# A change to a kernel

A Trainium2 kernel in raw Bass. Each change is traced through the code before it is run; then its result is given, and at the end why.

## The inputs

From the reference program:

~~~python
D_MODEL = 1024
BATCH = 1
SEQ = 512
DEPTH = 1
MIX_WIDTH = D_MODEL
CONV_WIDTH = MIX_WIDTH // 2
CONV_GROUPS = 8
CONV_K = 3
RET_WIDTH = MIX_WIDTH - CONV_WIDTH
RET_HEADS = 4
RET_HEAD_DIM = RET_WIDTH // RET_HEADS
RET_CHUNK = 128
ROPE_BASE = 10000.0
D_FF = 4 * D_MODEL
NORM_EPS = 1e-6
IN_COLS = 3 * CONV_WIDTH + 4 * RET_WIDTH
HEAD_DIM = 64
N_FOX_HEADS = 8
N_DSA_HEADS = 8
N_IDX_HEADS = 4
IDX_DIM = 64
TOPK_MAX = 256
Q_BLOCK = 128
N_BUCKETS = 32
MAX_DISTANCE = 128
D_FF_2 = 4 * D_MODEL
EPS = 1e-6
FOX_W = N_FOX_HEADS * HEAD_DIM
DSA_W = N_DSA_HEADS * HEAD_DIM
SPLIT_SIZES = [
    FOX_W, FOX_W, FOX_W,
    N_FOX_HEADS,
    DSA_W, DSA_W, DSA_W,
    N_IDX_HEADS * IDX_DIM,
    IDX_DIM,
    N_IDX_HEADS,
    D_MODEL, D_MODEL,
]
D_IN = int(sum(SPLIT_SIZES))
SPLIT_POINTS = [int(v) for v in np.cumsum(SPLIT_SIZES)[:-1]]
_drawn_inputs = setup_inputs
def setup_inputs(seed=0):
    out = dict(first_inputs(seed))
    for name, value in second_inputs(seed + 1).items():
        if name != "x":
            out[name + "_2"] = value
    return out
def setup_inputs(seed=0):
    import zlib
    import numpy as np
    out = dict(_drawn_inputs(seed))
    spreads = {}
    factors = {'ret_norm_g': 2.887,
     'g_norm1_2': 5.156,
     'b_forget_2': 7.234,
     'g_norm2_2': 3.928,
     'g_final_2': 2.906}
    for name, (base, spread) in spreads.items():
        noise = np.random.default_rng([zlib.crc32(name.encode()), seed]).standard_normal(out[name].shape)
        drawn = base * np.exp(spread * noise) if base else spread * noise
        out[name] = __import__('jax').numpy.asarray(drawn.astype(out[name].dtype))
    for name, factor in factors.items():
        out[name] = (out[name] * factor).astype(out[name].dtype)
    return out
~~~

## The kernel

This version passes the check below. Parts that the changes do not touch are left out, as marked.

~~~python
from contextlib import ExitStack
import concourse.bass as bass
import numpy as np
from concourse import mybir
F32 = mybir.dt.float32
F32R = mybir.dt.float32r
BF16 = mybir.dt.bfloat16
ALU = mybir.AluOpType
ACT = mybir.ActivationFunctionType
P = 128
T = 512
NT = T // P
D = 1024
KC = D // P
QW = D // 2
NQ = QW // P
DFF = 4 * D
NF = DFF // D
HEADS = 8
HD = 64
IDX_HEADS = 4
# ... lines 22 to 25 left out
BUCKETS = 32
NREL = T + P
MASKED = -3.0e38
TAKEN = -3.4e38
SA, SB, TR, OU = 4, 5, 6, 7
# ... lines 31 to 34 left out
VECS = [("norm1_g", KC), ("conv_w", 3 * NQ), ("conv_norm_g", NQ), ("ret_norm_g", NQ), ("norm2_g", KC),
# ... lines 36 to 42 left out
NVEC = _n
NORMS = ["n1", "n2", "n3", "n4", "n5"]
# ... lines 45 to 47 left out
TAT = {}
# ... lines 49 to 53 left out
SMALL = TAT["sel8"]
def tables():
# ... lines 56 to 63 left out
    n = np.maximum(T - 1 - np.arange(NREL), 0)
    large = 16 + (np.log(np.maximum(n, 1) / 16.0) / np.log(8.0) * 16).astype(np.int64)
    bucket = np.where(n < 16, n, np.minimum(large, BUCKETS - 1))
    t[:BUCKETS, TAT["onehot"]:][:, :NREL] = bucket[None, :] == np.arange(BUCKETS)[:, None]
# ... lines 68 to 72 left out
    for h in range(NQ):
        gamma = 1.0 - 2.0 ** (-5.0 - h)
        diff = np.arange(T)[None, :] - r[:, None]
        t[:, TAT["decay"] + h * T:][:, :T] = np.where(diff >= 0, gamma ** np.maximum(diff, 0), 0.0) * P ** -0.5
# ... lines 77 to 84 stand in the diff
    if not isinstance(n, int) or n > 0:
        eng.wait_ge(sem, n)
class Stage:
    def __init__(self, before, n, k, dmas=()):
        self.base = [b + (before.n if before and s < before.k else 0)
                     for s, b in enumerate(before.base if before else [1] * SLOTS)]
        self.raws = [b + (16 * before.n * before.dmas[s] if before and s < before.k else 0)
                     for s, b in enumerate(before.raws if before else [0] * SLOTS)]
        self.n, self.k = n, k
        self.dmas = list(dmas) or [1] * SLOTS
# ... lines 95 to 98 left out
def build(nc, tab, x, norm1_g, w_in, conv_w, conv_norm_g, ret_norm_g, w_out, norm2_g, w_up, w_down,
# ... lines 100 to 107 left out
    st_out = Stage(st_conv, KC // 4, 4)
# ... lines 109 to 112 left out
    st_out2 = Stage(st_bra, KC // 4, 4)
# ... lines 114 to 116 left out
    with ctx:
        def sb(name, shape, dt=F32, where=ctx):
            return where.enter_context(nc.sbuf_tensor(name, shape, dt))
        sems = {}
        def sem(name):
            if name not in sems:
                sems[name] = ctx.enter_context(nc.semaphore(name))
            return sems[name]
        xres = sb("xres", [P, KC, T])
        u_hi, u_lo = sb("u_hi", [P, KC, T], F32R), sb("u_lo", [P, KC, T], F32R)
        y_hi, y_lo = sb("y_hi", [P, KC, T], F32R), sb("y_lo", [P, KC, T], F32R)
        raw = sb("raw", [P, SLOTS, KC * P])
        w_hi, w_lo = sb("w_hi", [P, SLOTS, KC * P], F32R), sb("w_lo", [P, SLOTS, KC * P], F32R)
        small = sb("small", [P, SMALL])
        ident = small[:, TAT["ident"]:TAT["ident"] + P]
        group64 = small[:, TAT["group64"]:TAT["group64"] + P]
        flip8 = small[:, TAT["flip8"]:TAT["flip8"] + P]
        identb, causalb = sb("identb", [P, P], BF16), sb("causalb", [P, P], BF16)
        ones = sb("ones", [P, P])
        epsc = sb("epsc", [P, 1])
        vec = sb("vec", [P, NVEC])
# ... lines 138 to 143 stand in the diff
        top8 = sb("top8", [P, 8])
        nt = sb("nt", [P, 3, T])
        nsq = sb("nsq", [P, 2, T])
        nrs = sb("nrs", [P, T])
# ... lines 148 to 150 left out
        xtok = sb("xtok", [P, NT, D], where=start)
        start.close()
        acc = sb("acc", [P, 6 * D], where=one)
# ... lines 154 to 166 left out
        vrow = sb("vrow", [NVEC, P], where=pre)
        oneh = sb("oneh", [BUCKETS, NREL], where=pre)
        rbias = sb("rbias", [BUCKETS, HEADS], where=pre)
        fbrow = sb("fbrow", [HEADS, NREL], where=pre)
# ... lines 171 to 175 left out
        m_hi, m_lo = sb("m_hi", [P, KC, T], F32R, where=two), sb("m_lo", [P, KC, T], F32R, where=two)
# ... lines 177 to 180 left out
        index = ExitStack()
# ... lines 182 to 188 left out
        last = ExitStack()
        otok = sb("otok", [P, 2, D], where=last)
        last.close()
        ps = ctx.enter_context(nc.psum_tensor("ps", [P, 8, T], F32))
# ... lines 193 to 199 left out
        def _(sp):
            def load(st, s, i, *pairs):
                if st.raws[s] == 0:
                    sp.wait_ge(sem("x_in0"), 16)
                else:
                    sp.wait_ge(raw_ready[s], st.raws[s])
                wait(sp, lo_ready[s], st.turn(s, i))
                dst = raw[:, s, :].rearrange("p (k m) -> p k m", k=KC)
                for cut, src in pairs:
                    sp.dma_start(cut(dst), src).then_inc(raw_ready[s], 16)
            def whole(dst):
                return dst
            def cols(w, at, n=P):
# ... lines 213 to 220 stand in the diff
            with sp.Fori(0, NQ) as j:
                for s, at in enumerate([W1_CC, W1_CH, W1_CB]):
                    load(st_conv, s, j, (whole, cols(w_in, at + j * P)))
            with sp.Fori(0, KC // 4) as i:
                for s in range(4):
                    load(st_out, s, i, (whole, cols(w_out, i * 4 * P + s * P)))
            def mlp(st, up, down, with_ada):
                with sp.Fori(0, NF) as q:
                    for d in range(2):
                        with sp.Fori(0, 2) as i:
                            for s in range(4):
                                if d == 0:
                                    src = cols(up, q * D + i * 4 * P + s * P)
# ... lines 234 to 238 left out
                                if with_ada and s % 2:
                                    b = s // 2
                                    sp.wait_ge(sem(f"ada_used{b}"), q * 4 + 2 * d + i + 1)
                                    sp.wait_ge(sem("mix_done"), 1)
# ... lines 243 to 253 left out
            sp.wait_ge(sem("ada_sum"), 1)
            sp.wait_ge(sem("brow_out"), 16)
            shifted = bass.AP(bias_rows.tensor, 0, [[1, P], [NREL, HEADS], [1, T]])
            sp.dma_start(ftab[:], shifted).then_inc(sem("shifted_in"), 16)
            sp.dma_start(sel8[:], tab[0:HEADS, TAT["sel8"]:TAT["sel8"] + HEADS * P]).then_inc(sem("sel8_in"), 16)
# ... lines 259 to 271 left out
            for i in range(NT):
                sp.wait_ge(sem("otok0"), i + 1)
                sp.wait_ge(sem("otok1"), i + 1)
                sp.dma_start(out[0, i * P:(i + 1) * P, :], otok[:, i % 2, :]).then_inc(sem(f"out{i % 2}"), 16)
            sp.wait_ge(sem("out0"), 32)
            sp.wait_ge(sem("out1"), 32)
        @block.gpsimd
        def _(pool):
            for s in range(SLOTS):
                pool.sem_inc(lo_ready[s], 1)
            pool.memset(ones[:], 1.0).then_inc(sem("const"), 1)
            pool.memset(epsc[:], EPS).then_inc(sem("const"), 1)
# ... lines 284 to 287 left out
            for st in (st_ret, st_conv, st_out, st_mlp, st_idx, st_att, st_bra, st_out2, st_mlp2):
# ... lines 289 to 291 left out
                else:
                    with pool.Fori(0, st.n) as i:
# ... lines 294 to 296 left out
        def _(pe):
            def unit(st, s, i, r_hi, r_lo, chunk_ready=None, part=(0, KC), cols=P, ks=range(KC), bank=None,
                     opens=True, closes=True):
                bank = s if bank is None else bank
                if opens:
# ... lines 302 to 308 stand in the diff
                    for w, r in ((w_hi, r_hi), (w_hi, r_lo), (w_lo, r_hi)):
                        last = pe.matmul(ps[0:cols, bank, :], w[:, s, c], r[:, k, :],
                                         start=(k == ks[0] and w is w_hi and r is r_hi),
                                         stop=(k == ks[-1] and w is w_lo))
# ... lines 313 to 349 stand in the diff
                last.then_inc(sem(dst_sem), 1)
            def ret_scores(p):
                pe.wait_ge(sem("qk_ready"), 2 * p + 2)
                for b in range(NT):
                    if b >= 2:
                        pe.wait_ge(sem("sdec_ready"), NT * p + b - 1)
                    pe.matmul(ps[:, SA + b % 2, 0:T - b * P], kf[:, b * P:(b + 1) * P], qf[:, b * P:T],
                              start=True, stop=True).then_inc(sem("ret_s"), 1)
            def ret_out(p):
                pe.wait_ge(sem("vtok_ready"), p + 1)
                for b in range(NT):
                    pe.wait_ge(sem("sdec_ready"), NT * p + b + 1)
                    last = pe.matmul(ps[:, OU, b * P:T], vtok[:, b, :], sdec[:, b, 0:T - b * P],
                                     start=(b == 0), stop=(b == NT - 1))
                last.then_inc(sem("ret_o"), 1)
            def ret_sum(p):
                pe.wait_ge(sem("osq_ready"), p + 1)
# ... lines 367 to 373 stand in the diff
                    unit(st_ret, 1, j, u_hi, u_lo)
                if p is not None:
                    ret_out(p)
                pe.wait_ge(sem("vf_ready"), j + 1)
                turn_v(vf, "vf_turned")
                unit(st_ret, 2, j, u_hi, u_lo)
                if p is not None:
                    ret_sum(p)
                unit(st_ret, 3, j, u_hi, u_lo)
# ... lines 383 to 385 left out
            with pe.Fori(1, NQ) as j:
                ret(j, j - 1)
            def conv_sum(p):
                pe.wait_ge(sem("csq_ready"), p + 1)
                pe.matmul(ps[:, SB, :], group64, nsq[:, 1, :], start=True, stop=True
                          ).then_inc(sem("conv_sum"), 1)
            unit(st_conv, 0, 0, u_hi, u_lo)
            ret_scores(NQ - 1)
            unit(st_conv, 1, 0, u_hi, u_lo)
            ret_out(NQ - 1)
            unit(st_conv, 2, 0, u_hi, u_lo)
            ret_sum(NQ - 1)
            with pe.Fori(1, NQ) as j:
                unit(st_conv, 0, j, u_hi, u_lo)
# ... lines 400 to 416 stand in the diff
                        two_units(st, q * 4 + i, u_hi, u_lo, lambda k: pe.wait_ge(sem("norm_u"), before(norm) + k + 1))
                        for s in range(2, 4):
                            unit(st, s, q * 4 + i, u_hi, u_lo)
                    with pe.Fori(0, 2) as i:
                        for s in range(4):
                            unit(st, s, q * 4 + 2 + i, y_hi, y_lo,
                                 (lambda k: pe.wait_ge(sem("mlp_h"), q * KC + (mlp_before(name) + k + 1))) if s == 0 else None)
            square_sum("n2")
            mlp(st_mlp, "mlp", "n2")
            pe.wait_ge(sem("acc_done"), 2 * NF * 4 + 1)
            for m in range(6 * KC):
                last = pe.matmul(ps[:, SB, m:m + 1], acc[:, m * P:(m + 1) * P], ones[:, 0:1], start=True, stop=True)
            last.then_inc(sem("ada_sum"), 1)
            square_sum("n3")
            ready = lambda k: pe.wait_ge(sem("norm_u"), before("n3") + k + 1)
# ... lines 432 to 442 left out
            for i in range(NT):
                last = pe.transpose(ps[:, TR, i * 64:i * 64 + 32 + IDX_HEADS], fw[0:32 + IDX_HEADS, i * P:(i + 1) * P],
                                    ident[0:32 + IDX_HEADS, 0:32 + IDX_HEADS])
            last.then_inc(sem("wi_turned"), 1)
            def idx_scores(n):
                i, h = n // IDX_HEADS + 1, n % IDX_HEADS
                if n == 0:
                    pe.wait_ge(sem("qi_ready"), 3)
                    pe.wait_ge(sem("btab_ready"), HEADS)
# ... lines 452 to 456 left out
            def s_step(p, n, dsa):
# ... lines 458 to 467 left out
                if dsa:
                    last = pe.matmul(ps[:, bank, 0:keys], identb[:], sel[:, i, 0:keys], start=False, stop=True)
                else:
                    last = pe.matmul(ps[:, bank, keys - P:keys], identb[:], causalb[:], start=False, stop=True)
                last.then_inc(sem("att_s"), 1)
            def t_step(p, n):
# ... lines 474 to 479 left out
                for j in range(i + 1):
                    last = pe.transpose(ps[:, TR, j * P:(j + 1) * P], prob[:, n % 2, j * P:(j + 1) * P], ident)
                last.then_inc(sem("att_t"), 1)
            def pv(p, hh):
# ... lines 484 to 487 left out
                for j in range(NT):
                    last = pe.matmul(ps[b:b + HD, OU, j * P:T], vatok[:, j, b:b + HD], probt[:, j, j * P:T],
                                     start=(j == 0), stop=(j == NT - 1))
                last.then_inc(sem("att_o"), 1)
# ... lines 492 to 511 left out
            def halves(st, g, n=3):
                def one_half(s, h):
                    return lambda: unit(st, s, g, u_hi, u_lo, part=(h * KC // 2, (h + 1) * KC // 2),
                                        opens=(h == 0), closes=(h == 1))
# ... lines 516 to 525 left out
            pe.wait_ge(sem("relu_ready"), NT * (NT - 1))
# ... lines 527 to 535 left out
            pe.wait_ge(sem("ftab_ready"), HEADS)
# ... lines 537 to 544 left out
            def branch(m):
                pe.wait_ge(lo_ready[2], st_bra.turn(2, m) + 1)
                wait(pe, bank_free[2], st_bra.turn(2, m))
                for b, k0 in ((2, 0), (SA, NQ)):
                    for k in range(k0, k0 + NQ):
                        pe.wait_ge(sem("att_y"), k + 1)
                        c = slice(k * P, (k + 1) * P)
                        for w, r in ((w_hi, y_hi), (w_hi, y_lo), (w_lo, y_hi)):
                            last = pe.matmul(ps[:, b, :], w[:, 2, c], r[:, k, :],
                                             start=(k == k0 and w is w_hi and r is y_hi),
                                             stop=(k == k0 + NQ - 1 and w is w_lo))
                last.then_inc(used[2], 1)
            att(st_bra, halves(st_bra, 0, 2), 2 * NQ - 1, True)
            branch(0)
            with pe.Fori(1, KC) as m:
# ... lines 560 to 566 stand in the diff
            for i in range(NT):
                for c in range(2):
                    n = 2 * i + c
                    if n >= 4:
                        pe.wait_ge(sem(f"otok{c}"), i - 1)
                    if n == 0:
                        pe.wait_ge(sem("norm_u"), before("n5") + KC)
                    for m in range(4):
                        last = pe.transpose(ps[:, 4 + n % 4, m * P:(m + 1) * P],
                                            xres[:, 4 * c + m, i * P:(i + 1) * P], ident)
                    last.then_inc(sem("o_turned"), 1)
        @block.scalar
        def _(act):
            def ahead(st, s, i):
                t = s + AHEAD
                if t >= st.k:
                    t, i = t - st.k, i + 1
                act.wait_ge(raw_ready[t], st.landed(t, i))
                wait(act, used[t], st.turn(t, i))
                act.activation(w_hi[:, t, :], raw[:, t, :], ACT.Copy).then_inc(hi_ready[t], 1)
# ... lines 587 to 593 stand in the diff
                if name == "n3":
                    act.wait_ge(sem("both_sums"), 2)
                    act.activation(nrs[:], nrs[:], ACT.Sqrt).then_inc(sem("norm_root"), 1)
                    act.activation(nsq[:, 0, :], ps[:, TR, :], ACT.Sqrt, bias=epsc[:, 0:1], scale=1.0 / D
                                   ).then_inc(sem("root_f"), 1)
                else:
                    act.wait_ge(sem("norm_sum"), NORMS.index(name) + 1)
                    act.activation(nrs[:], ps[:, SA, :], ACT.Sqrt, bias=epsc[:, 0:1], scale=1.0 / D
                                   ).then_inc(sem("norm_root"), 1)
                if split:
                    for m in range(KC):
                        act.wait_ge(sem("norm_t"), before(name) + m + 1)
                        if shift is None:
                            act.activation(u_hi[:, m, :], nt[:, m % 3, :], ACT.Copy).then_inc(sem("norm_hi"), 1)
                        else:
                            act.activation(u_hi[:, m, :], nt[:, m % 3, :], ACT.Identity,
# ... lines 610 to 615 stand in the diff
                    src = src.rearrange("t (j p) -> (t j) p", p=P)
                elif name == "c_2":
                    src = src.rearrange("a (j p) -> (a j) p", p=P)
                else:
                    src = src.rearrange("(j p) -> j p", p=P)
                act.dma_start(vrow[VAT[name]:VAT[name] + n, :], src).then_inc(sem("vrow_in"), 16)
            act.dma_start(oneh[:], tab[0:BUCKETS, TAT["onehot"]:TAT["onehot"] + NREL]).then_inc(sem("bias_in"), 16)
            act.dma_start(rbias[:], rel_bias_2).then_inc(sem("bias_in"), 16)
# ... lines 624 to 645 stand in the diff
                wait(act, sem("vf_turned"), j)
                act.activation(vf[:], ps[:, 0, :], ACT.Copy).then_inc(bank_free[0], 1)
                act.wait_ge(bank_free[0], st_ret.turn(0, j) + 1)
                act.sem_inc(sem("vf_ready"), 1)
            def osq(p):
                act.wait_ge(sem("ret_o"), p + 1)
                act.activation(osb[:], ps[:, OU, :], ACT.Copy).then_inc(sem("osb_ready"), 1)
                act.activation(nsq[:, 0, :], ps[:, OU, :], ACT.Square).then_inc(sem("osq_ready"), 1)
            def ret_root(p):
                act.wait_ge(sem("ret_sum"), p + 1)
                act.activation(nrs[:], ps[:, SA, :], ACT.Sqrt, bias=epsc[:, 0:1], scale=1.0 / P
                               ).then_inc(sem("ret_root"), 1)
            def ret_hi(p):
                act.wait_ge(sem("ret_y"), p + 1)
                act.activation(y_hi[:, ds(NQ + p, 1), :], nt[:, 1:2, :], ACT.Copy).then_inc(sem("ret_hi"), 1)
# ... lines 661 to 680 left out
            def cc(j):
                act.wait_ge(used[0], st_conv.turn(0, j) + 1)
                wait(act, sem("prod_ready"), j)
                act.activation(ccs[:], ps[:, 0, :], ACT.Copy).then_inc(bank_free[0], 1)
            def csq(j):
                act.wait_ge(sem("ycv_done"), j + 1)
                wait(act, sem("conv_sum"), j)
                act.activation(nsq[:, 1, :], ycv[:], ACT.Square).then_inc(sem("csq_ready"), 1)
            def conv_root(p):
                act.wait_ge(sem("conv_sum"), p + 1)
                act.activation(sg[:], ps[:, SB, :], ACT.Sqrt, bias=epsc[:, 0:1], scale=1.0 / HD
                               ).then_inc(sem("conv_root"), 1)
            def conv_hi(p):
                act.wait_ge(sem("conv_t"), p + 1)
                act.activation(y_hi[:, ds(p, 1), :], nt[:, 0:1, :], ACT.Copy).then_inc(sem("conv_hi"), 1)
# ... lines 696 to 718 left out
            def mlp(st, name, next_norm):
                def up(q, i):
                    for s in range(4):
# ... lines 722 to 725 left out
                        act.activation(nsq[:, s % 2, :], ps[:, s, :], ACT.Relu).then_inc(bank_free[s], 1)
# ... lines 727 to 767 left out
            def relu(n):
# ... lines 769 to 774 left out
                act.activation(nsq[:, n % 2, 0:(i + 1) * P], ps[:, SA + n % 2, 0:(i + 1) * P], ACT.Relu,
                               scale=HD ** -0.5).then_inc(sem("relu_ready"), 1)
# ... lines 777 to 792 left out
            def exps(p, a):
                for n in (2 * a, 2 * a + 1):
                    keys = (n % NT + 1) * P
                    act.wait_ge(sem("att_logit"), 8 * p + n + 1)
                    act.activation(prob[:, n % 2, 0:keys], prob[:, n % 2, 0:keys], ACT.Exp, bias=mneg[:, n:n + 1],
                                   scale=-1.0, accum_out=rowsum[:, n:n + 1]).then_inc(sem("att_exp"), 1)
# ... lines 799 to 811 left out
            for h in range(HEADS):
                act.wait_ge(sem("ftab_s"), h + 1)
                if h == 0:
                    act.wait_ge(sem("btab_s"), HEADS)
                act.activation(ftab[:, h, :], ps[:, SA + h % 2, :], ACT.Copy).then_inc(sem("ftab_ready"), 1)
# ... lines 817 to 837 left out
            def gate(s, m):
                act.wait_ge(used[s], st_bra.turn(s, m) + 1)
                wait(act, sem("merged"), m)
                act.activation(nsq[:, s, :], ps[:, s, :], ACT.Sigmoid).then_inc(sem("gate_ready"), 1)
                act.wait_ge(sem("gate_ready"), 2 * m + s + 1)
                act.sem_inc(bank_free[s], 1)
            def m_round(m):
                act.wait_ge(sem("merged"), m + 1)
                act.activation(m_hi[:, ds(m, 1), :], nt[:, 2:3, :], ACT.Copy).then_inc(sem("m_hi"), 1)
# ... lines 847 to 871 left out
            norm("n5", split=False)
            for n in range(1, 2 * NT, 2):
# ... lines 874 to 877 left out
                act.activation(otok[:, i % 2, T:D], ps[:, 4 + n % 4, :], ACT.Copy).then_inc(sem("otok1"), 1)
        @block.vector
        def _(dve):
            def clear_total(name):
                dve.memset(nt[:, 2, :], 0.0).then_inc(sem("total"), 1)
                if name == "n3":
                    dve.memset(nt[:, 1, :], 0.0).then_inc(sem("total_f"), 1)
# ... lines 885 to 891 stand in the diff
                    dve.tensor_tensor(nt[:, 1, :], nt[:, 1, :], sq, ALU.add).then_inc(sem("total_f"), 1)
                    dve.scalar_tensor_tensor(nt[:, 2, :], sq, gsq[:, m:m + 1], nt[:, 2, :], ALU.mult, ALU.add
                                             ).then_inc(sem("total"), 1)
                else:
                    dve.tensor_tensor(nt[:, 2, :], nt[:, 2, :], sq, ALU.add).then_inc(sem("total"), 1)
            def norm(name, gain, dst=True, shift=None):
                if name == "n3":
                    dve.wait_ge(sem("sum_f"), 1)
                    dve.tensor_scalar(nrs[:], ps[:, TR, :], EPS / D, EPS * EPS, ALU.mult, ALU.add
                                      ).then_inc(sem("both_sums"), 1)
                    dve.wait_ge(sem("both_sums"), 1)
                    dve.wait_ge(sem("norm_sum"), NORMS.index(name) + 1)
                    dve.scalar_tensor_tensor(nrs[:], ps[:, SA, :], 1.0 / D, nrs[:], ALU.mult, ALU.add
                                             ).then_inc(sem("both_sums"), 1)
                dve.wait_ge(sem("norm_root"), NORMS.index(name) + 1)
                dve.reciprocal(nrs[:], nrs[:]).then_inc(sem("norm_rinv"), 1)
                dve.wait_ge(sem("norm_rinv"), NORMS.index(name) + 1)
                def lo(m):
                    dve.wait_ge(sem("norm_hi"), before(name) + m + 1)
                    if shift is None:
                        dve.tensor_tensor(u_lo[:, m, :], nt[:, m % 3, :], u_hi[:, m, :], ALU.subtract
                                          ).then_inc(sem("norm_u"), 1)
                    else:
                        dve.scalar_tensor_tensor(u_lo[:, m, :], nt[:, m % 3, :], ada[:, shift + m:shift + m + 1],
                                                 u_hi[:, m, :], ALU.add, ALU.subtract).then_inc(sem("norm_u"), 1)
                for m in range(KC):
                    if not dst:
                        dve.scalar_tensor_tensor(xres[:, m, :], xres[:, m, :], gain(m), nrs[:], ALU.mult, ALU.mult
                                                 ).then_inc(sem("norm_u"), 1)
                        continue
                    if m >= 3:
                        dve.wait_ge(sem("norm_u"), before(name) + m - 2)
                    dve.scalar_tensor_tensor(nt[:, m % 3, :], xres[:, m, :], gain(m), nrs[:], ALU.mult, ALU.mult
                                             ).then_inc(sem("norm_t"), 1)
                    if m >= 1:
                        lo(m - 1)
                if dst:
                    lo(KC - 1)
            def col(name):
                return lambda m: vec[:, VAT[name] + m:VAT[name] + m + 1]
            for s in range(SLOTS):
                dve.sem_inc(bank_free[s], 1)
            for b in range(2):
                dve.sem_inc(sem(f"ada_used{b}"), 1)
            dve.sem_inc(sem("acc_done"), 1)
# ... lines 937 to 955 stand in the diff
            def rotate(s, j, dst):
                dve.wait_ge(used[s], st_ret.turn(s, j) + 1)
                h = P // 2
                dve.wait_ge(sem("rotated"), 2 * j + s - 1) if not (isinstance(j, int) and 2 * j + s - 1 <= 0) else None
                dve.tensor_tensor(nt[0:h, 2, :], ps[h:P, s, :], sinr[h:P, :], ALU.mult).then_inc(sem("swapped"), 1)
                dve.tensor_tensor(nt[h:P, 2, :], ps[0:h, s, :], sinr[0:h, :], ALU.mult).then_inc(sem("swapped"), 1)
                dve.tensor_tensor(dst[:], ps[:, s, :], cosr, ALU.mult).then_inc(bank_free[s], 1)
                dve.wait_ge(sem("swapped"), 4 * j + 2 * s)
                dve.wait_ge(bank_free[s], st_ret.turn(s, j) + 1)
                dve.tensor_tensor(dst[:], dst[:], nt[:, 2, :], ALU.add).then_inc(sem("rotated"), 1)
                dve.wait_ge(sem("rotated"), 2 * j + s)
                dve.sem_inc(sem("qk_ready"), 1)
            def ret_decay(p):
                for b in range(NT):
                    dve.wait_ge(sem("ret_s"), NT * p + b + 1)
                    n = T - b * P
                    dve.tensor_tensor(sdec[:, b:b + 1, 0:n], ps[:, SA + b % 2:SA + b % 2 + 1, 0:n],
                                      decay[:, ds(p, 1), 0:n], ALU.mult).then_inc(sem("sdec_ready"), 1)
            def ret_norm(p):
                dve.wait_ge(sem("ret_root"), p + 1)
                dve.reciprocal(nrs[:], nrs[:]).then_inc(sem("ret_rinv"), 1)
                dve.wait_ge(sem("ret_rinv"), p + 1)
                dve.wait_ge(sem("osb_ready"), p + 1)
                dve.scalar_tensor_tensor(nt[:, 0, :], osb[:], vec[:, ds(VAT["ret_norm_g"] + p, 1)], nrs[:],
                                         ALU.mult, ALU.mult).then_inc(sem("ret_t"), 1)
                dve.wait_ge(sem("ret_t"), p + 1)
                dve.wait_ge(sem("silu_ready"), p + 1)
                dve.tensor_tensor(nt[:, 1, :], nt[:, 0, :], silu[:], ALU.mult).then_inc(sem("ret_y"), 1)
            def ret_lo(p):
                dve.wait_ge(sem("ret_hi"), p + 1)
                dve.tensor_tensor(y_lo[:, ds(NQ + p, 1), :], nt[:, 1:2, :], y_hi[:, ds(NQ + p, 1), :], ALU.subtract
                                  ).then_inc(sem("yret_ready"), 1)
            def silus(j):
                dve.wait_ge(sem("sg_ready"), j + 1)
                wait(dve, sem("ret_y"), j)
                dve.tensor_tensor(silu[:], ps[:, 3, :], sg[:], ALU.mult).then_inc(sem("silu_ready"), 1)
                dve.wait_ge(sem("silu_ready"), j + 1)
                dve.sem_inc(bank_free[3], 1)
# ... lines 994 to 999 stand in the diff
                rotate(2, j, kf)
                ret_norm(j - 1)
                silus(j)
                ret_lo(j - 1)
            def conv(j):
# ... lines 1005 to 1007 left out
                dve.tensor_tensor(prod[:, 2:T + 2], ps[:, 1, :], ccs[:], ALU.mult).then_inc(sem("prod_ready"), 1)
                dve.wait_ge(sem("prod_ready"), j + 1)
                dve.sem_inc(bank_free[1], 1)
                taps = [vec[:, ds(VAT["conv_w"] + t * NQ + j, 1)] for t in range(3)]
                wait(dve, sem("conv_t"), j)
                dve.tensor_scalar(ycv[:], prod[:, 2:T + 2], taps[2], None, ALU.mult).then_inc(sem("conv_y1"), 1)
# ... lines 1014 to 1021 left out
                dve.tensor_tensor(ycv[:], ps[:, 2, :], ycv[:], ALU.mult).then_inc(sem("ycv_done"), 1)
                dve.wait_ge(sem("ycv_done"), j + 1)
                dve.sem_inc(bank_free[2], 1)
            def conv_norm(p):
# ... lines 1026 to 1028 left out
                dve.scalar_tensor_tensor(nt[:, 0, :], ycv[:], vec[:, ds(VAT["conv_norm_g"] + p, 1)], sg[:],
                                         ALU.mult, ALU.mult).then_inc(sem("conv_t"), 1)
# ... lines 1031 to 1038 left out
            with dve.Fori(1, NQ) as j:
# ... lines 1040 to 1044 left out
            def add(st, n, s, i, m, scale, done):
                dve.wait_ge(used[s], st.turn(s, n) + 1)
                dve.wait_ge(bank_free[s], st.turn(s, n))
                dve.scalar_tensor_tensor(xres[:, ds(m, 1), :], ps[:, s:s + 1, :], scale, xres[:, ds(m, 1), :],
                                         ALU.mult, ALU.add).then_inc(sem(done), 1)
                dve.wait_ge(sem(done), i + 1)
# ... lines 1051 to 1060 stand in the diff
                n = q * 4 + 2 * d + i
                dve.wait_ge(sem(f"ada_in{b}"), 16 * (n + 1))
                dve.wait_ge(sem("acc_done"), 2 * n + b + 1)
                a = acc[:, ds(i * 3 * D + b * 3 * D // 2, 3 * D // 2)]
                dve.scalar_tensor_tensor(a, adaw[:, b, :], vec[:, ds(VAT["c_2"] + 2 * q + d, 1)], a,
                                         ALU.mult, ALU.add).then_inc(sem("acc_done"), 1)
                dve.wait_ge(sem("acc_done"), 2 * n + b + 2)
                dve.sem_inc(sem(f"ada_used{b}"), 1)
            def mlp(st, name, scale, with_ada, next_norm):
                def up(q):
                    with dve.Fori(0, 2) as i:
                        for s in range(4):
# ... lines 1073 to 1078 left out
                            dve.tensor_tensor(y_lo[:, m, :], nt[:, s % 2:s % 2 + 1, :], y_hi[:, m, :], ALU.subtract
# ... lines 1080 to 1082 left out
                                ada_piece(q, 0, i, s // 2)
                def down(q, i, last=False):
                    for s in range(4):
                        if with_ada and s % 2:
# ... lines 1087 to 1093 stand in the diff
                    with dve.Fori(0, 2) as i:
                        down(q, i)
                up(NF - 1)
                clear_total(next_norm)
                for i in range(2):
                    down(NF - 1, i, True)
# ... lines 1100 to 1105 stand in the diff
                              ).then_inc(sem("ada_ready"), 1)
            dve.wait_ge(sem("ada_ready"), 1)
            dve.scalar_tensor_tensor(gain1[:], ada[:, KC:2 * KC], 1.0, vec[:, VAT["g_norm1_2"]:VAT["g_norm1_2"] + KC],
                                     ALU.add, ALU.mult).then_inc(sem("gains"), 1)
            dve.scalar_tensor_tensor(gain2[:], ada[:, 4 * KC:5 * KC], 1.0,
                                     vec[:, VAT["g_norm2_2"]:VAT["g_norm2_2"] + KC], ALU.add, ALU.mult
                                     ).then_inc(sem("gains"), 1)
            dve.wait_ge(sem("gains"), 2)
            dve.tensor_tensor(gain1[:], gain1[:], vec[:, VAT["final_norm_g"]:VAT["final_norm_g"] + KC], ALU.mult
                              ).then_inc(sem("gains"), 1)
            dve.wait_ge(sem("gains"), 3)
            norm("n3", lambda m: gain1[:, m:m + 1], shift=0)
            dve.wait_ge(sem("root_f"), 1)
            dve.reciprocal(nsq[:, 0, :], nsq[:, 0, :]).then_inc(sem("rinv_f"), 1)
            dve.wait_ge(sem("rinv_f"), 1)
            for m in range(KC):
                g = VAT["final_norm_g"] + m
                dve.scalar_tensor_tensor(xres[:, m, :], xres[:, m, :], vec[:, g:g + 1], nsq[:, 0, :],
                                         ALU.mult, ALU.mult).then_inc(sem("x_final"), 1)
# ... lines 1125 to 1127 left out
            for h in range(HEADS):
                dve.wait_ge(sem("btab_s"), h + 1)
                dve.tensor_copy(btab[:, h, :], ps[:, SA + h % 2, :]).then_inc(sem("btab_ready"), 1)
            dve.wait_ge(sem("fw_ready"), 1)
            dve.wait_ge(sem("norm_u"), before("n3") + KC)
            f = fw[0:HEADS, :]
            dve.tensor_scalar(nt[0:HEADS, 1, :], f, bfor[:, 0:1], None, ALU.add).then_inc(sem("fgate_z"), 1)
            dve.tensor_scalar(nt[0:HEADS, 2, :], f, bfor[:, 0:1], 0.0, ALU.add, ALU.min).then_inc(sem("fgate_z"), 1)
            dve.wait_ge(sem("fgate_z"), 2)
            dve.scalar_tensor_tensor(nt[0:HEADS, 1, :], nt[0:HEADS, 2, :], -2.0, nt[0:HEADS, 1, :],
                                     ALU.mult, ALU.add).then_inc(sem("fgate_abs"), 1)
            dve.memset(nrs[0:HEADS, :], 1.0).then_inc(sem("fgate_one"), 1)
            dve.wait_ge(sem("wi_turned"), 1)
            for i in range(NT):
                last = dve.tensor_scalar(wtok[:, IDX_HEADS * i:IDX_HEADS * (i + 1)],
                                         ps[:, TR, i * 64 + 32:i * 64 + 32 + IDX_HEADS], IDX_HEADS ** -0.5, None, ALU.mult)
            last.then_inc(sem("wtok_ready"), 1)
# ... lines 1145 to 1152 left out
            for n in range(IDX_HEADS * (NT - 1)):
# ... lines 1154 to 1158 left out
                if h == 0:
                    dve.tensor_scalar(wk, nsq[:, n % 2, 0:keys], w, 0.0, ALU.mult, ALU.add).then_inc(sem("idx_acc"), 1)
# ... lines 1161 to 1244 left out
                dve.wait_ge(sem("m_hi"), m + 1)
                dve.tensor_tensor(m_lo[:, ds(m, 1), :], nt[:, 2:3, :], m_hi[:, ds(m, 1), :], ALU.subtract
                                  ).then_inc(sem("m_ready"), 1)
            with dve.Fori(0, KC) as m:
                merge_branches(m)
            dve.wait_ge(sem("m_ready"), KC)
# ... lines 1251 to 1277 left out
~~~

## The check

Each version is built for the chip and then run in the instruction-level simulator with its race detector on. The run must end, and the outputs must be finite and agree with the reference within bounds. A version can fail by a data race, a semaphore race, a deadlock, NaN or inf, wrong values, a read of memory that it has not written, or a refusal by the build. The simulator fills memory that was never written with NaN and refuses most reads of bytes that still belong to an earlier tile.

## Change 1, to the kernel above

~~~diff
--- before.py
+++ after.py
@@ -77,8 +77,6 @@
     return t
 def before(name):
     return KC * NORMS.index(name)
-def total_before(name):
-    return (KC + 1) * NORMS.index(name)
 def mlp_before(name):
     return NF * KC * MLPS.index(name)
 def wait(eng, sem, n):
@@ -138,6 +136,8 @@
         ada = sb("ada", [P, 6 * KC])
         gain1, gain2 = sb("gain1", [P, KC]), sb("gain2", [P, KC])
         gsq = sb("gsq", [P, KC])
+        gones = sb("gones", [P, P])
+        rootc = sb("rootc", [P, NT])
         bfor = sb("bfor", [HEADS, 1])
         rowsum, rinv, mneg = sb("rowsum", [P, 8]), sb("rinv", [P, 8]), sb("mneg", [P, 8])
         wtok = sb("wtok", [P, NT * IDX_HEADS])
@@ -213,8 +213,6 @@
                 return w.rearrange("(k p) n -> p k n", p=P)[:, :, ds(at, n)]
             for i in range(NT):
                 sp.dma_start(xtok[:, i, :], x[0, i * P:(i + 1) * P, :]).then_inc(sem(f"x_in{i}"), 16)
-                if i == 0:
-                    sp.dma_start(small[:], tab[:, 0:SMALL]).then_inc(sem("small_in"), 16)
             with sp.Fori(0, NQ) as j:
                 for s, at in enumerate([W1_RV, W1_RQ, W1_RK, W1_RG]):
                     load(st_ret, s, j, (whole, cols(w_in, at + j * P)))
@@ -302,7 +300,7 @@
                     pe.wait_ge(lo_ready[s], st.turn(s, i) + 1)
                     wait(pe, bank_free[s], st.turn(s, i))
                 last = None
-                for k in range(*part):
+                for k in ks[part[0]:part[1]]:
                     if chunk_ready:
                         chunk_ready(k)
                     c = slice(k * P, k * P + cols)
@@ -313,37 +311,48 @@
                 if closes:
                     last.then_inc(used[s], 1)
             def square_sum(name):
+                pe.wait_ge(sem("total"), before(name) - KC + KC)
+                pe.matmul(ps[:, SA, :], ones[:], nt[:, 2, :], start=True, stop=False)
                 if name == "n3":
-                    pe.wait_ge(sem("total_f"), KC + 1)
-                    pe.matmul(ps[:, TR, :], ones[:], nt[:, 1, :], start=True, stop=True).then_inc(sem("sum_f"), 1)
-                pe.wait_ge(sem("total"), total_before(name) + KC + 1)
-                pe.matmul(ps[:, SA, :], ones[:], nt[:, 2, :], start=True, stop=True).then_inc(sem("norm_sum"), 1)
-            def two_units(st, i, r_hi, r_lo, chunk_ready):
-                for k in range(KC):
+                    pe.wait_ge(sem("total_f"), KC)
+                    pe.matmul(ps[:, TR, :], ones[:], nt[:, 1, :], start=True, stop=False)
+                pe.wait_ge(sem("norm_sq"), before(name) + KC)
+                if name == "n3":
+                    pe.matmul(ps[:, TR, :], ones[:], nsq[:, (KC - 1) % 2, :], start=False, stop=True
+                              ).then_inc(sem("sum_f"), 1)
+                    pe.wait_ge(sem("gones"), 1)
+                pe.matmul(ps[:, SA, :], gones[:] if name == "n3" else ones[:], nsq[:, (KC - 1) % 2, :],
+                          start=False, stop=True).then_inc(sem("norm_sum"), 1)
+            def two_units(st, i, r_hi, r_lo, chunk_ready, ks=range(KC), part=(0, KC)):
+                for n in range(*part):
                     for s in range(2):
-                        unit(st, s, i, r_hi, r_lo, chunk_ready if s == 0 else None, part=(k, k + 1),
-                             opens=(k == 0), closes=(k == KC - 1))
+                        unit(st, s, i, r_hi, r_lo, chunk_ready if s == 0 else None, part=(n, n + 1), ks=ks,
+                             opens=(n == 0), closes=(n == KC - 1))
             for s in range(SLOTS):
                 pe.sem_inc(used[s], 1)
             pe.wait_ge(sem("small_in"), 16)
-            pe.wait_ge(sem("vrow_in"), 16 * len(VECS))
-            pe.transpose(ps[:, 3, 0:NVEC], vrow[:], ident[0:NVEC, 0:NVEC]).then_inc(sem("vec_turned"), 1)
-            pe.wait_ge(sem("bias_in"), 32)
-            pe.matmul(ps[0:HEADS, 1, :], rbias[:], oneh[:, 0:T], start=True, stop=True)
-            pe.matmul(ps[0:HEADS, 2, 0:P], rbias[:], oneh[:, T:NREL], start=True, stop=True
-                      ).then_inc(sem("brow_done"), 1)
+            for i in range(NT):
+                pe.wait_ge(sem(f"x_in{i}"), 16)
+                for m in range(KC):
+                    t = pe.transpose(ps[:, m, i * P:(i + 1) * P], xtok[:, i, m * P:(m + 1) * P], ident)
+                    if i == NT - 1:
+                        t.then_inc(sem("x_turned"), 1)
+            pe.wait_ge(sem("const"), 2)
             for m in range(KC):
-                if m >= 4:
-                    pe.wait_ge(sem("x_ready"), m - 3)
-                for i in range(NT):
-                    if m == 0:
-                        pe.wait_ge(sem(f"x_in{i}"), 16)
-                    last = pe.transpose(ps[:, 4 + m % 4, i * P:(i + 1) * P], xtok[:, i, m * P:(m + 1) * P], ident)
-                last.then_inc(sem("x_turned"), 1)
-            pe.wait_ge(sem("const"), 2)
-            pe.wait_ge(sem("x_ready"), KC)
-            pe.wait_ge(sem("brow_read"), 2)
-            square_sum("n1")
+                pe.wait_ge(sem("norm_sq"), m + 1)
+                if m == 0:
+                    pe.wait_ge(sem("x_ready"), 1)
+                last = pe.matmul(ps[:, 0, :], ones[:], nsq[:, m % 2, :], start=(m == 0), stop=(m == KC - 1))
+                last.then_inc(sem("n1_added" if m < KC - 1 else "norm_sum"), 1)
+                if m == 2:
+                    pe.wait_ge(sem("vrow_in"), 16 * len(VECS))
+                    pe.wait_ge(sem("x_ready"), 2)
+                    pe.transpose(ps[:, 1, 0:NVEC], vrow[:], ident[0:NVEC, 0:NVEC]).then_inc(sem("vec_turned"), 1)
+            def bias_rows_made():
+                pe.wait_ge(sem("bias_in"), 32)
+                pe.matmul(ps[0:HEADS, 2, :], rbias[:], oneh[:, 0:T], start=True, stop=True)
+                pe.matmul(ps[0:HEADS, 3, 0:P], rbias[:], oneh[:, T:NREL], start=True, stop=True
+                          ).then_inc(sem("brow_done"), 1)
             def turn_v(src, dst_sem):
                 for i in range(NT):
                     last = pe.transpose(ps[:, TR, i * P:(i + 1) * P], src[:, i * P:(i + 1) * P], ident)
@@ -367,7 +376,12 @@
                 pe.matmul(ps[:, SA, :], ones[:], nsq[:, 0, :], start=True, stop=True).then_inc(sem("ret_sum"), 1)
             def ret(j, p):
                 if p is None:
+                    pe.wait_ge(sem("x_ready"), KC)
+                    bias_rows_made()
+                    pe.wait_ge(sem("norm_root"), 1)
+                    pe.wait_ge(sem("vec_ready"), 1)
                     two_units(st_ret, j, u_hi, u_lo, lambda k: pe.wait_ge(sem("norm_u"), before("n1") + k + 1))
+                    pe.wait_ge(sem("brow_read"), 2)
                 else:
                     unit(st_ret, 0, j, u_hi, u_lo)
                     ret_scores(p)
@@ -400,17 +414,19 @@
                 unit(st_conv, 1, j, u_hi, u_lo)
                 conv_sum(j - 1)
                 unit(st_conv, 2, j, u_hi, u_lo)
-            conv_sum(NQ - 1)
-            def wout(st, r_hi, r_lo, ready):
-                with pe.Fori(0, KC // 4) as i:
-                    for s in range(4):
-                        unit(st, s, i, r_hi, r_lo, ready if s == 0 else None)
             def y_ready(k):
                 if k < NQ:
                     pe.wait_ge(sem("ycv_ready"), k + 1)
                 else:
                     pe.wait_ge(sem("yret_ready"), k - NQ + 1)
-            wout(st_out, y_hi, y_lo, y_ready)
+            order = [NQ + k for k in range(NQ)] + list(range(NQ))
+            two_units(st_out, 0, y_hi, y_lo, y_ready, order, (0, NQ))
+            conv_sum(NQ - 1)
+            two_units(st_out, 0, y_hi, y_lo, y_ready, order, (NQ, KC))
+            for s in range(2, 4):
+                unit(st_out, s, 0, y_hi, y_lo)
+            for s in range(4):
+                unit(st_out, s, 1, y_hi, y_lo)
             def mlp(st, name, norm):
                 with pe.Fori(0, NF) as q:
                     with pe.Fori(0, 2) as i:
@@ -560,7 +576,11 @@
                 unit(st_bra, 0, m, u_hi, u_lo)
                 unit(st_bra, 1, m, u_hi, u_lo)
                 branch(m)
-            wout(st_out2, m_hi, m_lo, lambda k: pe.wait_ge(sem("m_ready"), k + 1))
+            two_units(st_out2, 0, m_hi, m_lo, lambda k: pe.wait_ge(sem("m_ready"), k + 1))
+            for s in range(2, 4):
+                unit(st_out2, s, 0, m_hi, m_lo)
+            for s in range(4):
+                unit(st_out2, s, 1, m_hi, m_lo)
             square_sum("n4")
             mlp(st_mlp2, "mlp2", "n4")
             square_sum("n5")
@@ -587,7 +607,7 @@
             def square(name, m, x_sem, x0, n=None):
                 n = m if n is None else n
                 act.wait_ge(sem(x_sem), x0 + m + 1)
-                act.wait_ge(sem("total"), total_before(name) + m)
+                act.wait_ge(sem("total"), before(name) - KC + m)
                 act.activation(nsq[:, n % 2:n % 2 + 1, :], xres[:, ds(m, 1), :], ACT.Square
                                ).then_inc(sem("norm_sq"), 1)
             def norm(name, shift=None, split=True):
@@ -610,6 +630,7 @@
                                            bias=ada[:, shift + m:shift + m + 1]).then_inc(sem("norm_hi"), 1)
             for s in range(SLOTS):
                 act.sem_inc(hi_ready[s], 1)
+            act.dma_start(small[:], tab[:, 0:SMALL]).then_inc(sem("small_in"), 16)
             for name, n in VECS:
                 src = rows[name]
                 if name == "conv_w":
@@ -624,22 +645,25 @@
             act.dma_start(bfor[:], b_forget_2.rearrange("(h a) -> h a", a=1)).then_inc(sem("bfor_in"), 16)
             act.dma_start(rope[:], tab[:, TAT["cos"]:TAT["cos"] + 2 * T].rearrange("p (a t) -> p a t", a=2)
                           ).then_inc(sem("rope_in"), 16)
+            for m in range(KC):
+                act.wait_ge(sem("x_turned"), m + 1)
+                if m >= 2:
+                    act.wait_ge(sem("n1_added"), m - 1)
+                act.activation(nsq[:, m % 2, :], ps[:, m, :], ACT.Square).then_inc(sem("norm_sq"), 1)
             for s in range(AHEAD):
                 act.wait_ge(raw_ready[s], st_ret.landed(s, 0))
                 act.activation(w_hi[:, s, :], raw[:, s, :], ACT.Copy).then_inc(hi_ready[s], 1)
+            act.wait_ge(sem("const"), 2)
+            norm("n1")
             act.wait_ge(sem("brow_done"), 1)
-            act.activation(fbrow[:, 0:T], ps[0:HEADS, 1, :], ACT.Copy).then_inc(sem("brow_read"), 1)
-            act.activation(fbrow[:, T:NREL], ps[0:HEADS, 2, 0:P], ACT.Copy).then_inc(sem("brow_read"), 1)
+            act.activation(fbrow[:, 0:T], ps[0:HEADS, 2, :], ACT.Copy).then_inc(sem("brow_read"), 1)
+            act.activation(fbrow[:, T:NREL], ps[0:HEADS, 3, 0:P], ACT.Copy).then_inc(sem("brow_read"), 1)
             act.wait_ge(sem("brow_read"), 2)
             act.dma_start(bias_rows, fbrow[:]).then_inc(sem("brow_out"), 16)
-            act.wait_ge(sem("const"), 2)
             act.wait_ge(sem("vec_turned"), 1)
             act.wait_ge(sem("brow_out"), 16)
             act.dma_start(decay[:], tab[:, TAT["decay"]:TAT["decay"] + NQ * T].rearrange("p (a t) -> p a t", a=NQ)
                           ).then_inc(sem("decay_in"), 16)
-            for m in range(KC):
-                square("n1", m, "x_ready", 0)
-            norm("n1")
             def ret_act(j, p):
                 ahead(st_ret, 0, j)
                 act.wait_ge(used[0], st_ret.turn(0, j) + 1)
@@ -885,7 +909,7 @@
             def add_square(name, m, n=None):
                 n = m if n is None else n
                 dve.wait_ge(sem("norm_sq"), before(name) + m + 1)
-                dve.wait_ge(sem("total"), total_before(name) + m + 1)
+                dve.wait_ge(sem("total"), before(name) - KC + m + 1)
                 sq = nsq[:, n % 2, :]
                 if name == "n3":
                     dve.wait_ge(sem("total_f"), m + 1)
@@ -937,19 +961,15 @@
             dve.wait_ge(sem("small_in"), 16)
             dve.tensor_copy(identb[:], ident).then_inc(sem("masks"), 1)
             dve.tensor_copy(causalb[:], small[:, TAT["causal"]:TAT["causal"] + P]).then_inc(sem("masks"), 1)
-            dve.wait_ge(sem("vec_turned"), 1)
-            dve.tensor_copy(vec[:], ps[:, 3, 0:NVEC]).then_inc(sem("vec_ready"), 1)
             dve.memset(prod[:, 0:2], 0.0).then_inc(sem("prod_zero"), 1)
-            clear_total("n1")
             for m in range(KC):
                 dve.wait_ge(sem("x_turned"), m + 1)
-                dve.tensor_copy(xres[:, m, :], ps[:, 4 + m % 4, :]).then_inc(sem("x_ready"), 1)
-                if m > 0:
-                    add_square("n1", m - 1)
-            add_square("n1", KC - 1)
-            dve.wait_ge(sem("brow_out"), 16)
-            dve.memset(acc[:], 0.0).then_inc(sem("acc_zero"), 1)
+                dve.wait_ge(sem("norm_sq"), m + 1)
+                dve.tensor_copy(xres[:, m, :], ps[:, m, :]).then_inc(sem("x_ready"), 1)
+            dve.wait_ge(sem("vec_turned"), 1)
+            dve.tensor_copy(vec[:], ps[:, 1, 0:NVEC]).then_inc(sem("vec_ready"), 1)
             dve.wait_ge(sem("vec_ready"), 1)
+            dve.wait_ge(sem("x_ready"), KC)
             norm("n1", col("norm1_g"))
             dve.wait_ge(sem("rope_in"), 16)
             dve.wait_ge(sem("decay_in"), 16)
@@ -994,6 +1014,8 @@
             rotate(1, 0, qf)
             rotate(2, 0, kf)
             silus(0)
+            dve.wait_ge(sem("brow_out"), 16)
+            dve.memset(acc[:], 0.0).then_inc(sem("acc_zero"), 1)
             with dve.Fori(1, NQ) as j:
                 ret_decay(j - 1)
                 rotate(1, j, qf)
@@ -1051,10 +1073,11 @@
                 dve.sem_inc(bank_free[s], 1)
             def wout(st, scale, done, next_norm):
                 clear_total(next_norm)
-                with dve.Fori(0, KC // 4) as i:
+                for i in range(KC // 4):
                     for s in range(4):
                         add(st, i, s, i * 4 + s, i * 4 + s, scale(i * 4 + s), done)
-                        add_square(next_norm, i * 4 + s, s)
+                        if i * 4 + s < KC - 1:
+                            add_square(next_norm, i * 4 + s)
             wout(st_out, lambda m: 1.0, "x_mixed", "n2")
             norm("n2", col("norm2_g"))
             def ada_piece(q, d, i, b):
@@ -1087,7 +1110,7 @@
                             ada_piece(q, 1, i, s // 2)
                         add(st, q * 4 + 2 + i, s, q * KC + i * 4 + (mlp_before(name) + s), i * 4 + s,
                             scale(i * 4 + s), "mlp_x")
-                        if last:
+                        if last and i * 4 + s < KC - 1:
                             add_square(next_norm, i * 4 + s)
                 with dve.Fori(0, NF - 1) as q:
                     up(q)
@@ -1100,6 +1123,8 @@
             dve.wait_ge(sem("acc_zero"), 1)
             dve.tensor_tensor(gsq[:], vec[:, VAT["final_norm_g"]:VAT["final_norm_g"] + KC],
                               vec[:, VAT["final_norm_g"]:VAT["final_norm_g"] + KC], ALU.mult).then_inc(sem("gsq"), 1)
+            dve.wait_ge(sem("gsq"), 1)
+            dve.tensor_scalar(gones[:], ones[:], gsq[:, KC - 1:KC], None, ALU.mult).then_inc(sem("gones"), 1)
             mlp(st_mlp, "mlp", lambda m: 1.0, True, "n3")
             dve.wait_ge(sem("ada_sum"), 1)
             dve.tensor_tensor(ada[:], ps[:, SB, 0:6 * KC], vec[:, VAT["b_ada_2"]:VAT["b_ada_2"] + 6 * KC], ALU.add
~~~

### Trace

1. Hunks in order.
- `total_before` goes; `total` is counted from `before(name) - KC`.
- New SBUF tensors `gones` [P,P] and `rootc` [P,NT].
- The load of `small` moves from the SP queue to the ACT queue.
- `unit` iterates `ks[part[0]:part[1]]`.
- `square_sum` adds the last square on PE (banks SA, TR); `two_units` gains `ks` and `part`.
- PE start: all x transposes go to banks 0-7, n1 sums go to bank 0, vec to bank 1, bias rows to banks 2 and 3.
- `ret(0)` gains waits; `wout` on PE is unrolled.
- ACT squares x from PSUM, and `norm("n1")` moves before the brow copies.
- DVE copies xres from banks 0-7, moves the `acc` memset, skips the last `add_square`, and makes `gones`.

2. Start, PE. Transposes run i = 0..3, m = 0..7, and only i = 3 increments `x_turned`, 8 in all. ACT waits `x_turned >= m+1`, then reads bank m. At m = 0 PE may still write banks 1-7, but not bank 0. PE completes matmuls in program order, so x_turned = m+1 means bank m is finished. DVE waits `x_turned` and `norm_sq >= m+1`, so ACT and DVE read bank m one after the other.

3. n1 sums. PE m = 0 waits `norm_sq >= 1` and `x_ready >= 1`, then writes bank 0. Both readers of bank 0 are done. ACT m = 2 rewrites nsq slot 0 after `n1_added >= 1`; m = 7 waits `n1_added >= 6`, the matmul of m = 5 in slot 1. Seven `n1_added` and one `norm_sum` result. Bank 1: the vec transpose waits `x_ready >= 2`, and `x_ready` follows `norm_sq >= 2`. It is placed after the m = 2 matmul and clears only bank 1's bits, so bank 0's accumulation survives.

4. Where does `norm("n1")` read the sum? PE writes `ps[:, 0, :]`, with stop at m = 7, and increments `norm_sum`. The `norm` on ACT is printed:
`act.activation(nrs[:], ps[:, SA, :], ACT.Sqrt, bias=epsc[:, 0:1], scale=1.0 / D)`.
SA = 4. The diff hunk at `@@ -587` ends at `def norm(...)` and the next one begins at the shift line; neither changes that read. Does any other path put the sum in bank 4? The new PE start writes bank 4 only with the transpose of x chunk 4; `square_sum("n1")` is removed and its call is not re-added. The first later writes to SA are `ret_scores`, after head 0. So nrs = sqrt(x chunk 4 transposed / D + eps), rather than the root of the mean square.

5. Value of that read. x is roughly of unit size and signed, so x/1024 + 1e-6 is negative for about half the elements. The Sqrt of a negative input has no stated result; the Trainium skill lists special results only for zero, NaN and infinities, and does not say what a negative gives. A square root of a negative number is NaN by ordinary arithmetic. The DVE then takes `dve.reciprocal(nrs[:], nrs[:])` and multiplies into nt, from which u_hi and u_lo are made, so NaN would reach every product.

6. Is there a race at that same read first? ACT waits `norm_sum >= 1`. DVE's `tensor_copy(xres[:, 4, :], ps[:, 4, :])` also reads bank 4. `norm_sum` follows PE's m = 7 matmul, which waits `norm_sq >= 8`. Nothing in that chain waits `x_ready` past 2. DVE's copy of bank 4 waits `norm_sq >= 5`. So ACT's read of bank 4 and DVE's read of bank 4 lack an order through semaphores. Two reads of one bank × quadrant by different engines collide on the chip, as the Trainium skill's PSUM page states. In time: DVE's copies each take about half a microsecond, and ACT passes two weight splits (`for s in range(AHEAD)`) with K = 1024 columns before `norm`. The copy of bank 4 is very likely over by then. Whether the detector flags unordered pure reads depends on its rule; step 2 shows that the author orders such reads deliberately with `norm_sq`.

7. Is nrs written elsewhere, or are lines hidden that fix the bank? Lines 587 to 593 stand in the diff and show only `square` and the head of `norm`. The body from `if name == "n3":` on is printed in full and unaltered. The `rootc` tensor has no user in the printed lines.

8. PSUM reuse afterwards. PE waits `x_ready >= KC` ahead of `bias_rows_made`, which writes banks 2 and 3, read by ACT after `brow_done`. `two_units` for `st_ret` uses banks 0 and 1, after `norm_root >= 1` and `vec_ready >= 1`. If the sum had been read from bank 0, `norm_root` would guard exactly that; the wait suggests that bank 0 was meant. Units 2 and 3 come after `brow_read >= 2`.

9. Deadlock check. ACT's `norm("n1")` needs `norm_t` from DVE, which needs `vec_ready`, which needs `vec_turned` on PE after m = 2, which needs `vrow_in` from ACT's earlier DMAs and `x_ready >= 2`. No cycle appears. The raw loads on SP wait `x_in0 >= 16`, unaffected by the move of `small`.
PE needs `brow_read` after `two_units`. ACT copies it after `norm`, whose hi splits need nothing from PE beyond the sums. ACT issues `decay_in` after `brow_out`, and DVE waits for it after its own norm. This closes.

10. `total` counts for n2. `before("n2") - KC` = 0. `clear_total` gives 1 and seven `add_square` calls give 8 in all; `square_sum` waits `before(name) - KC + KC` = 8, which is met. For n3 the offset is 8 and the wait is 16. `norm_sq` for n1 is 8, so `before("n2") + KC` = 16 agrees. The seventh add gives `total` = 8, and ACT's square m = 7 waits total >= 7, so slot 1 is free of m = 5. PE reads slot 1 (KC-1 odd) after `norm_sq >= 16`.

11. `gones` is `ones * gsq[KC-1]` per partition. It is the stationary operand, with partition as the contraction, so each row p is weighted by g² of chunk 7. `gones` waits are met after `gsq`. `order` in `unit` gives ks[0] = NQ, hence start on k = 4, and the stop on `ks[-1]` = 3 is right.
`conv_sum` writes SB = 5 between two open groups in banks 0 and 1; the banks differ. Growth in SBUF is 512 + 16 bytes per partition.

12. `acc` memset moves after `silus(0)`, with the `brow_out` wait moved along. `xtok` reads by PE precede it through `x_turned`. `acc` may overlay `start` and `pre` tensors, and their reads end before `brow_out` and `vec_turned`, which DVE has waited for.

13. Weighing. Certain on every schedule: `norm("n1")` roots bank 4, which holds transposed x, with negatives under the Sqrt. The possible one is the unordered pair of reads on bank 4 in step 6; it concerns reads only and the copy is probably far ahead in time. It is met at the same instruction, so a detector that counts PSUM read pairs would speak first. The forecast is NaN from the Sqrt, with wrong finite values only if the Sqrt folded negatives, and with the bank conflict as the other risk.

Verdict before the run: it produces NaN or inf (chance of passing: 4 in 100).

### Result

The version failed with a data race.

~~~text
PsumBankConflict: PSUM bank conflict (core 0): Activation READ(ps) and the earlier DVE READ(ps) both use PSUM bank 4, partitions 0-31, and nothing orders them: the earlier instruction is DVE instruction #8 and engine Activation is only synchronized with DVE instructions through #5.
Prior Instruction I-5006 : DVE TensorCopy wait:S[norm_sq]>=5 out=[dt.float32@xres_set+2048:[[4096, 128], [1, 512]]] in=[dt.float32@ps_set+2048:[[4096, 128], [1, 512]]]  update:S[x_ready]++1
Current Instruction I-3507 : ACT Activation wait:S[norm_sum]>=1 out=[dt.float32@nrs_set:[[512, 128], [1, 512]]] in=[dt.float32@ps_set+2048:[[4096, 128], [1, 512]], dt.float32@epsc_set:[[1, 128], [1, 1]], 0.0009765625, 0] func=ActivationFunctionType.Sqrt  update:S[norm_root]++1
~~~

## Trying a fix

Steps 4 and 6 found this. I-5006, DVE #8, is the m = 4 copy (`norm_sq` >= 5); I-3507 roots bank 4 after `norm_sum` >= 1, with DVE known only through #5, the m = 1 copy. `norm` must read bank 0 for "n1", where PE puts the sum.

~~~diff
--- before.py
+++ after.py
@@ -619,5 +619,5 @@
                 else:
                     act.wait_ge(sem("norm_sum"), NORMS.index(name) + 1)
-                    act.activation(nrs[:], ps[:, SA, :], ACT.Sqrt, bias=epsc[:, 0:1], scale=1.0 / D
+                    act.activation(nrs[:], ps[:, 0 if name == "n1" else SA, :], ACT.Sqrt, bias=epsc[:, 0:1], scale=1.0 / D
                                    ).then_inc(sem("norm_root"), 1)
                 if split:
~~~

DVE's only read of bank 0 precedes `x_ready` >= 1, which PE awaits before its first sum matmul, so `norm_sum` orders the root after it. PE reuses bank 0 only after `norm_root` >= 1. Norms n2, n4 and n5 keep SA; no count or space changes. The first fault may have hidden another, in the interleaved `st_out` units, whose ACT and Pool order is partly left out, or in the moved `acc` memset; the printed counts agree, so passing is likely. Chance of passing: 86 in 100.

The patched version passed the check.

The run confirms that the root taken from bank 0 is ordered and gives values within bounds; the patched version was not run on a chip. The patch cures the fault and gives up no overlap and no part of the change. The forecast's "DVE's only read of bank 0" holds only up to the n1 root: `add` later reads `ps[:, s:s+1, :]` with s = 0.

## Why change 1 failed

Two engines that access one bank × quadrant at the same time collide, reads included, by the Trainium skill's PSUM page. Before the change, PE waited `x_ready >= KC` ahead of `square_sum("n1")`, so every copy of x out of PSUM came before the sum and hence before the root.

A chip would be harmed: the root would be of x, not of the mean square, whatever the timing. An actual collision needs the two reads to overlap there, which is not run.

The trace in hindsight. Step 4 found the wrong bank and step 6 the unordered pair, including that the chain never waits `x_ready` past 2. The error is in step 6's weighing, "The copy of bank 4 is very likely over by then", and step 13's "possible one". The check asks whether anything orders the accesses, so elapsed time closes nothing. Step 6 also left open whether read pairs count, although the PSUM page it cited includes reads against reads. Step 9's "need nothing from PE beyond the sums" is too broad: the hi splits wait for `norm_t`, and DVE gives that only after `vec_ready`, which needs PE's `vec_turned`, as the same step says earlier. Its finding of no deadlock is unchanged.

Step 13 itself said that a detector counting read pairs "would speak first", yet the verdict ranked NaN above it. The conflict is raised at the very instruction that would compute the root, before its result could be used. NaN from the Sqrt was therefore not shown by any run.

The patched version has neither fault, since both sit in the one read that was changed.

To carry over. When a change moves a PSUM result to another bank, follow every consumer's bank index. A reader left on the old bank is also a bank conflict with any other engine's read or write in the same bank × quadrant that nothing orders against it, however far apart in time the two seem.
